# Two transformer layers: attention, HGRN recurrence, expert feed-forward, pooling mixer

A Trainium2 kernel in raw Bass, and a series of changes to it. Each change is traced through the code, then its result is given.

The kernel runs 512 tokens of width 1024 through two layers, with buffers placed by hand through `at(name, off, shape)`, so that later tensors reuse the bytes of earlier ones. Weights arrive in units through `Stream`, which splits each unit into a high and a low F32R part; the matmuls add high-by-high, high-by-low and low-by-high products. Each engine has its own instruction list and one counting semaphore. `op` returns a token of semaphore and count, and later instructions name the tokens on which they wait. `Banks` hands out the eight PSUM banks together with the tokens of their last users, and Python generators interleave the phases by yielding between pieces of emitted work.

## The inputs

The reference program's inputs, by name, type and shape:

~~~text
x: float32 [1, 512, 1024]
positions: int32 [1, 512]
norm1_w: float32 [1, 1024]
w_in: float32 [1, 1024, 4864]
q_norm_w: float32 [1, 64]
k_norm_w: float32 [1, 64]
attn_sinks: float32 [1, 8]
hgrn_lower_bounds: float32 [2, 512]
hgrn_norm_w: float32 [1, 128]
w_branch_attn: float32 [1, 512, 1024]
w_branch_hgrn: float32 [1, 512, 1024]
w_out: float32 [1, 1024, 1024]
norm2_w: float32 [1, 1024]
w_router_group: float32 [1, 1024, 4]
b_router_group: float32 [1, 4]
w_router_expert: float32 [1, 1024, 32]
b_router_expert: float32 [1, 32]
w_gate_experts: float32 [1, 32, 1024, 512]
w_up_experts: float32 [1, 32, 1024, 512]
w_down_experts: float32 [1, 32, 512, 1024]
ffn1_norm_2: float32 [1, 1024]
ffn1_w_gate_2: float32 [1, 1024, 2816]
ffn1_w_up_2: float32 [1, 1024, 2816]
ffn1_w_down_2: float32 [1, 2816, 1024]
mix_norm_2: float32 [1, 1024]
w_in_2: float32 [1, 1024, 2048]
q_norm_2: float32 [1, 64]
k_norm_2: float32 [1, 64]
rel_bias_2: float32 [1, 8, 257]
pool_w_2: float32 [1, 4, 128, 128]
pool_scale_2: float32 [1, 512]
w_out_2: float32 [1, 1024, 1024]
ffn2_norm_2: float32 [1, 1024]
ffn2_w_gate_2: float32 [1, 1024, 2816]
ffn2_w_up_2: float32 [1, 1024, 2816]
ffn2_w_down_2: float32 [1, 2816, 1024]
final_norm_2: float32 [1, 1024]
~~~

## The kernel

This version passes the check below. Parts that the changes do not touch are left out, as marked.

~~~python
from contextlib import ExitStack
import concourse.bass as bass
from concourse import mybir
ALU = mybir.AluOpType
ACT = mybir.ActivationFunctionType
AX = mybir.AxisListType
F32 = mybir.dt.float32
F32R = mybir.dt.float32r
I32 = mybir.dt.int32
U32 = mybir.dt.uint32
T, D, NB = 512, 1024, 4
EPS = 1e-6
WIN = 64
NE = 32
FF = 512
DFF = 2816
NEG = -1e30
CW = {}
_o = 0
for _n, _w in (("ident", 128), ("ustrict", 128), ("ones", 128), ("fold", 64), ("iota", WIN), ("cmask", 128),
               ("rc16", 64), ("e64", 32), ("step8", 8), ("dec8", 8), ("invf", 8)):
    CW[_n] = (_o, _w)
# ... lines 23 to 25 left out
NMASK = 8 * 128
class Eng:
    def __init__(self, sem):
        self.sem, self.n, self.seen, self.items = sem, 0, {}, []
    def op(self, fn, *deps, inc=True):
        waits = self.waits(deps)
        if inc:
            self.n += 1
        self.items.append(("op", waits, fn, (self.sem, 1) if inc else None))
        return (self.sem, self.n) if inc else None
    def dma(self, fn, slot, *deps):
# ... lines 37 to 59 left out
class Banks:
# ... lines 61 to 65 left out
    def span(self, lo, hi):
        self.lo, self.hi, self.at = lo, hi, lo
    def take(self, n=1):
        for _ in range(16):
            b = self.at
            if b % n == 0 and b + n <= self.hi and not any(self.held[b:b + n]):
                break
            self.at = self.at + 1 if self.at + 1 < self.hi else self.lo
        else:
            raise ValueError("no bank is free")
        self.at = b + n if b + n < self.hi else self.lo
        return self.hold(b, n)
    def hold(self, b, n=1):
# ... lines 79 to 81 left out
        return b, [self.free[b + i] for i in range(n)]
    def give(self, b, tok, n=1):
        for i in range(n):
            self.free[b + i] = tok
            self.held[b + i] = False
class Stream:
# ... lines 88 to 100 left out
    def load_to(self, j):
        while self.loaded < min(j, self.fence):
# ... lines 103 to 108 left out
            self.loaded += 1
    def split_to(self, j):
        while self.split < min(j, self.fence):
            self.split_hi()
            self.split_lo()
# ... lines 114 to 136 left out
    def ahead(self, i):
        if i == 0 and self.split < min(self.taken + 1, self.fence):
            self.split_hi()
        if i == 1 and self.rounded:
            self.split_lo()
    def take(self, key):
        u = self.taken
        assert self.plan[u][0] == key, (self.plan[u][0], key)
        self.split_to(u + (1 if self.spread else self.nh))
        self.taken += 1
        _, _, kc, n = self.plan[u]
        h = self.hi[u % self.nh][:, 0:kc * n].rearrange("p (k n) -> p k n", k=kc)
        l = self.lo[u % self.nh][:, 0:kc * n].rearrange("p (k n) -> p k n", k=kc)
        return u, h, l, self.sp[u]
    def done(self, u, tok):
        self.dn[u] = tok
    def raw_end(self, i):
        return self.sp[max(u for u in range(-self.nr, len(self.plan)) if u % self.nr == i)]
    def hl_end(self, i):
        return self.dn[max(u for u in range(-self.nh, len(self.plan)) if u % self.nh == i)]
# ... lines 157 to 162 left out
class G:
    pass
def make_plan_moe(I):
    plan = []
    def gu(e):
# ... lines 168 to 178 left out
FCUTS = [(0, 512), (512, 1024), (1024, 1408)]
# ... lines 180 to 190 left out
INP = [("qa", 0, 512), ("kv", 512, 768), ("qh", 768, 1280), ("gh", 2304, 2816), ("fh", 1280, 1792), ("ih", 1792, 2304),
# ... lines 192 to 209 left out
def program(nc, I, out):
# ... lines 211 to 214 left out
    KB = 1024
    ring = base
    arena = base + 64 * KB
    def at(name, off, shape, dt=F32):
        n = 4
        for s in shape[1:]:
            n *= s
        o = arena + int(off * KB)
        assert o % 32 == 0 and o + n <= end, (name, off, n, end - arena)
        return nc.alloc_sbuf_tensor_at(name, shape, dt, offset=o)
    with ctx:
        def sem(name):
            return ctx.enter_context(nc.semaphore(name))
        def slot(name):
            return [sem(name), 0]
        PS = ctx.enter_context(nc.psum_tensor("PS", [128, 8, 512], F32))
# ... lines 231 to 236 left out
        zsp = nc.dram_tensor("zsp", [16, 128, 512], F32)
        x_sb = at("x_sb", 0, [128, NB, D])
        C1 = at("C1", 16, [128, NC1])
        SM = at("SM", 19.25, [128, 176])
        def cst(n):
            o, w = CW[n]
            return C1[:, o:o + w]
# ... lines 244 to 253 left out
        PI = at("PI", 20.0625, [128, 8], I32)
# ... lines 255 to 266 left out
        pool = lambda *a, **k: g.pool.op(*a, **k)
        def mm(o, l, r, st, sp, *deps, inc=False):
            return pe(lambda e: e.matmul(o, l, r, start=st, stop=sp), *deps, inc=inc)
        def tr(o, i, *deps, inc=False):
            return pe(lambda e: e.transpose(o, i, ident), *deps, inc=inc)
        def tt(o, a, b, op, *deps, on=dve):
            return on(lambda e: e.tensor_tensor(o, a, b, op), *deps)
        def ts(o, a, s1, s2, op0, op1, *deps, on=dve):
            if op1 is None:
                return on(lambda e: e.tensor_scalar(o, a, s1, None, op0), *deps)
            return on(lambda e: e.tensor_scalar(o, a, s1, s2, op0, op1), *deps)
        def stt(o, a, s, b, op0, op1, *deps):
            return dve(lambda e: e.scalar_tensor_tensor(out=o, in0=a, scalar=s, in1=b, op0=op0, op1=op1), *deps)
        def af(o, i, f, *deps, scale=1.0, bias=0.0, acc=None):
            if acc is not None:
                return act(lambda e: e.activation(o, i, f, bias=bias, scale=scale, accum_out=acc), *deps)
            return act(lambda e: e.activation(o, i, f, bias=bias, scale=scale), *deps)
        def red(o, i, op, *deps):
            return dve(lambda e: e.tensor_reduce(o, i, AX.X, op), *deps)
        def cp(o, i, *deps):
            return dve(lambda e: e.tensor_copy(o, i), *deps)
        def acp(o, i, *deps):
            return act(lambda e: e.copy(o, i), *deps)
        def rcp(o, i, *deps):
            return dve(lambda e: e.reciprocal(o, i), *deps)
        def bc(a, axis, shape):
            return a.unsqueeze(axis).broadcast_to(shape)
        def hilo(h, l, src, *deps):
            a = acp(h, src, *deps)
            b = tt(l, src, h.bitcast(F32), ALU.subtract, a, *deps)
            return [a, b]
        M1 = at("M1", 21, [128, NC2])
        MK = at("MK", 24, [128, NMASK], U32)
        WQK = at("WQK", 28, [128, 10, 64])
        HNW = at("HNW", 30.5, [128, 128])
        POS = at("POS", 31, [128, 4], I32)
        def cdma(dst, src, s=None):
            return g.sp.dma(lambda e: e.dma_start(dst, src), s or s_const)
        s_first = slot("s_first")
# ... lines 306 to 321 left out
        def norm_steps(xs, x_done, xs_read, order=(0, 1, 2, 3)):
            for tb in order:
                c = slice(tb, tb + 1)
                a = af(xs[:, tb, :], x_sb[:, tb, :], ACT.Square, x_done[tb], xs_read, acc=ss4[:, c])
                b = ts(ms4[:, c], ss4[:, c], 1.0 / D, EPS, ALU.mult, ALU.add, a)
                b = af(sd4[:, c], ms4[:, c], ACT.Sqrt, b)
                yield tb, [rcp(rs4[:, c], sd4[:, c], b), a]
        def transposed(xs, scaled, evac, order=(0, 1, 2, 3)):
            fr = {c: g.banks.hold(c)[1] for c in range(8)}
            for tb in order:
                for c in range(8):
                    t = tr(PS[:, c, tb * 128:tb * 128 + 128], xs[:, tb, c * 128:c * 128 + 128], scaled[tb],
                           fr[c] if tb == order[0] else None, t_c0, inc=tb == order[3])
                    if tb == order[3]:
                        fr[c] = t
            for c in range(8):
                g.banks.give(c, evac(c, fr[c]))
        def norm_t(xs, wcol, th, tl, x_done, xs_read, t_read, st, order=(0, 1, 2, 3)):
            scaled = {}
            for tb, r in norm_steps(xs, x_done, xs_read, order):
                scaled[tb] = ts(xs[:, tb, :], x_sb[:, tb, :], rs4[:, tb:tb + 1], None, ALU.mult, None, r)
            st.split_to(st.taken + 2)
            toks = []
            def evac(c, t):
                h = af(th[:, c, :], PS[:, c, :], ACT.Copy, t, t_c0, t_read, scale=wcol[:, c:c + 1])
                l = stt(tl[:, c, :], PS[:, c, :], wcol[:, c:c + 1], th[:, c, :].bitcast(F32), ALU.mult, ALU.subtract,
                        h, t_read)
                toks.append([h, l])
                return [h, l]
            transposed(xs, scaled, evac, order)
            return toks
        def dense_steps(st, key, nu, orient, xh, xl, xdeps, nbk, evac):
            k0 = 0
            for ui in range(nu):
                u, h, l, tok = st.take(key)
                kc = h.shape[1]
                for i in range(nbk):
                    n = h.shape[2] if orient == "a" else 512
                    fr = g.banks.hold(i)[1] if ui == 0 else None
                    o = PS[:, i, 0:n]
                    for kk in range(kc):
                        k = k0 + kk
                        s0 = ui == 0 and kk == 0
                        s1 = ui == nu - 1 and kk == kc - 1
                        dp = [tok, fr if s0 else None, xdeps[k]]
                        if orient == "a":
                            xa, xb = xh[:, k, i * 128:i * 128 + 128], xl[:, k, i * 128:i * 128 + 128]
                            mm(o, xa, h[:, kk, :], s0, False, dp)
                            mm(o, xa, l[:, kk, :], False, False)
                            t = mm(o, xb, h[:, kk, :], False, s1, inc=kk == kc - 1)
                        else:
                            wh, wl = h[:, kk, i * 128:i * 128 + 128], l[:, kk, i * 128:i * 128 + 128]
                            mm(o, wh, xh[:, k, :], s0, False, dp)
                            mm(o, wh, xl[:, k, :], False, False)
                            t = mm(o, wl, xh[:, k, :], False, s1, inc=kk == kc - 1)
                    if i == nbk - 1:
                        st.done(u, t)
                    if ui == nu - 1:
                        g.banks.give(i, evac(i, i, t))
                    g.last = t
                    if st.spread:
                        st.ahead(i)
                    yield 1
                k0 += kc
# ... lines 386 to 427 left out
        RP = at("RP", 31.125, [128, 4, 8])
        ANG, KF, CS, SN = (at(n, 128 + 0.125 * i, [128, 4, 8]) for i, n in enumerate(("ANG", "KF", "CSt", "SNt")))
        COS, SIN = at("COS", 31.25, [128, 4, 8]), at("SIN", 31.375, [128, 4, 8])
        KI = at("KI", 128.5, [128, 4, 8], I32)
        PF = at("PF", 128.625, [128, 4])
# ... lines 433 to 457 left out
        QS = at("QS", 31.5, [128, 40])
        amask = M1[:, 0:256]
        SS = at("SS", 31.75, [128, 40])
        t_at = []
        def attention():
# ... lines 463 to 478 left out
            R = [at(f"R{i}", 80 + 1.25 * i, [128, 4, 10, 8]) for i in range(4)]
# ... lines 480 to 513 left out
            def scores(it):
                n, j = it // 2, it % 2
                W = 256 if n else 128
                k0 = (n - 1) * 128 if n else 0
                s = sA[it % 2][:, :, 0:W]
                c = SS[:, 20 * (it % 2):20 * (it % 2) + 20]
                mx, es, l, nm = c[:, 0:4], c[:, 4:8], c[:, 8:12], c[:, 12:16]
                b, fr = g.banks.take(2)
                for par in range(2):
                    for jj in range(2):
                        pr = 2 * j + jj
                        t = mm(PS[:, b + par, jj * 256:jj * 256 + W], qT[par * 64:par * 64 + 64, pr, n * 128:n * 128 + 128],
                               kT[par * 64:par * 64 + 64, j, k0:k0 + W], True, True, t_qT, fr, inc=jj == 1)
                pv = PS[:, b:b + 2, :].rearrange("p b (c w) -> p (b c) w", w=256)[:, :, 0:W]
                so = sink[:, 4 * j:4 * j + 4].rearrange("p (c e) -> p e c", e=2)
                t = stt(s, pv, 0.125, bc(amask[:, 256 - W:256], 1, [128, 4, W]), ALU.mult, ALU.add, t, t_c,
                        t_sfree[it % 2])
                g.banks.give(b, t, 2)
                t2 = red(mx, s, ALU.max, t)
                t2 = tt(mx.rearrange("p (e c) -> p e c", e=2), mx.rearrange("p (e c) -> p e c", e=2), so, ALU.max, t2)
                t4 = tt(es.rearrange("p (e c) -> p e c", e=2), so, mx.rearrange("p (e c) -> p e c", e=2), ALU.subtract, t2)
                t3 = ts(nm, mx, -1.0, None, ALU.mult, None, t2)
                te = [af(s[:, q, :], s[:, q, :], ACT.Exp, t3, t, bias=nm[:, q:q + 1], acc=l[:, q:q + 1]) for q in range(4)]
                te.append(af(es, es, ACT.Exp, t4))
                return n, j, W, s, c, te
            def weights(st_):
                n, j, W, s, c, te = st_
                it = 2 * n + j
                t5 = tt(c[:, 8:12], c[:, 8:12], c[:, 4:8], ALU.add, te)
                t5 = rcp(c[:, 16:20], c[:, 8:12], t5)
                return tt(s, s, bc(c[:, 16:20], 2, [128, 4, W]), ALU.mult, t5, te)
            def turned(st_, t6):
                n, j, W, s, c, te = st_
                it = 2 * n + j
                ev = []
                for kb in range(W // 128):
                    b, fr = g.banks.take()
                    for hh in range(4):
                        t = tr(PS[:, b, hh * 128:hh * 128 + 128], s[:, hh, kb * 128:kb * 128 + 128], t6, fr, inc=hh == 3)
                    a = acp(pTb[it % 2][:, kb, :, :].rearrange("p h q -> p (h q)"), PS[:, b, :], t, t_pT[it % 2])
                    g.banks.give(b, a)
                    ev.append(a)
                t_sfree[it % 2] = ev
                return ev
            def values(st_, ev):
                n, j, W, s, c, te = st_
                it, nkb = 2 * n + j, W // 128
# ... lines 561 to 615 left out
        def hgrn():
            E = [at("E0", 96, [128, T]), at("E1", 98, [128, T])]
            QE = [at("QE0", 100, [128, T]), at("QE1", 102, [128, T])]
            KE = [at("KE0", 104, [128, T]), at("KE1", 106, [128, T])]
            AT = [at("AT0", 108, [128, T]), at("AT1", 110, [128, T])]
            ho = at("ho", 112, [128, 4, NB, 128])
            St = at("St", 120, [128, 128])
            QB = at("QB", 120.5, [128, T])
            KN = at("KN", 122.5, [128, 3, 128])
            TK = nc.alloc_sbuf_tensor_at("TK", [128, T], F32, offset=spare)
# ... lines 626 to 684 left out
            def tail(h):
                AH = AT[h % 2]
                b3 = bb[:, h, :]
                tb0 = [scans[h], kks[h]]
                t1 = af(QB[:, :], b3, ACT.Exp, tb0, s_free[0])
                bv = b3.rearrange("p (n w) -> p n w", w=128)
                t = tt(TK[:, :].rearrange("p (n w) -> p n w", w=128), bv, bv[:, :, 127:128].broadcast_to([128, 4, 128]),
                       ALU.subtract, tb0, s_free[1])
                t = af(TK[:, :], TK[:, :], ACT.Exp, t, scale=-1.0)
                te = af(eb[:, :], bv[:, :, 127], ACT.Exp, tb0, s_free[3])
                t1 = tt(QB[:, :], QB[:, :], qh[:, h, :], ALU.mult, t1, on=pool)
                t = tt(TK[:, :], TK[:, :], kh[:, h, :], ALU.mult, t, on=pool)
                t_tk.append(t)
                gv = gs[:, :, h * 128:h * 128 + 128]
                t_gs.append(tt(gv, gv, bc(HNW[:, :], 1, [128, NB, 128]), ALU.mult, t_gs, t_c, on=pool))
                yield 1
                yield 1
                b, fr = g.banks.take()
                for c in range(3):
                    t2 = tr(PS[:, b, c * 128:c * 128 + 128], TK[:, c * 128:c * 128 + 128], t, fr, inc=c == 2)
                a = acp(KN[:, :, :].rearrange("p c k -> p (c k)"), PS[:, b, 0:384], t2, s_free[2])
                g.banks.give(b, a)
                yield 1
                bo, fro = g.banks.take()
                tS = s_free[3]
                for c in range(4):
                    o = PS[:, bo, c * 128:c * 128 + 128]
                    v = vh[:, c, h * 128:h * 128 + 128]
                    if c < 3:
                        b, fr = g.banks.take()
                        t3 = mm(PS[:, b, 0:128], KN[:, c, :], v, True, True, a, t_vh, fr, inc=True)
                    t = mm(o, AH[:, c * 128:c * 128 + 128], v, True, c == 0, tA[h % 2], t_vh, fro, inc=c == 0)
# ... lines 717 to 736 left out
                t4 = af(hs, hs, ACT.Exp, t4, scale=-0.5)
                a = tt(ho[:, h, :, :], ho[:, h, :, :], gs[:, :, h * 128:h * 128 + 128], ALU.mult, a, tsq, t_gs, on=pool)
                yield 1
                a = tt(ho[:, h, :, :], ho[:, h, :, :], bc(hs, 2, [128, NB, 128]), ALU.mult, a, t4)
                yield 1
                b, fr = g.banks.take()
                for c in range(4):
                    t2 = tr(PS[:, b, c * 128:c * 128 + 128], ho[:, h, c, :], a, fr, inc=c == 3)
                x = hilo(hTh[:, h, :], hTl[:, h, :], PS[:, b, :], t2, scans[h], kks[h], tE, tQ, tK, s_free)
                g.banks.give(b, x)
                g.t_hT.append(x)
                t_ho.append([a, t2])
                yield 1
            t_tk = []
            todo = [(h, lv) for h in range(4) for lv in range(8)]
            tails = []
            td, sc, pr = {}, {}, {}
            for i in range(len(todo) + 3):
                if 0 <= i - 1 < len(todo):
                    sc[i - 1] = scaled(*todo[i - 1], (i - 1) % 2, td.get(i - 1))
                if i < len(todo) and todo[i][1] < 7:
                    td[i] = decay(*todo[i], i % 2)
                if 0 <= i - 2 < len(todo):
                    pr[i - 2] = products(*todo[i - 2], (i - 2) % 2, *sc[i - 2])
                if i >= 3:
                    place(*todo[i - 3], *pr[i - 3])
                    if todo[i - 3][1] == 7:
                        tails.append(tail(todo[i - 3][0]))
                for q in list(tails):
                    next(q, None)
                yield 1
            g.hgrn_levels = [tE, tQ, tK, t_tk]
            for q in tails:
                yield from q
            g.hgrn_end = [t_ho, g.t_hT, tE, tQ, tK, tA, s_free, t_gs]
            g.hTh, g.hTl = hTh, hTl
        aTh, aTl = at("aTh", 96, [128, 4, T], F32R), at("aTl", 80, [128, 4, T], F32R)
        mTh, mTl = at("mTh", 32, [128, 8, T], F32R), at("mTl", 48, [128, 8, T], F32R)
        zr = [[at(f"zr{c}{i}", o[i // 4] + 2 * (i % 4), [128, 512]) for i in range(8)]
              for c, o in enumerate(((40, 56), (112, 120)))]
        s_zr = [[slot(f"s_zr{c}{i}") for i in range(8)] for c in range(2)]
        t_aT, t_mT, ta_, zl = [], [], {}, {}
        t_z0 = [[], []]
        def branch_loads(c):
            for i in range(4):
                for w in range(2):
                    q = 2 * i + w
                    t = g.pool.dma(lambda e, q=q, w=w, i=i: e.dma_start(zr[c][q][:, :], zsp[8 * w + 4 * c + i, :, :]),
                                   s_zr[c][q], t_z, t_z0[c])
                    zl[c, q] = t
        def ev_ba(c):
            def f(i, b, t):
                for q in (2 * i, 2 * i + 1):
                    zl[c, q] = af(zr[c][q][:, :], zr[c][q][:, :], ACT.Sigmoid, zl[c, q])
                z = zr[c][2 * i]
                ta_[c, i] = tt(z[:, :], z[:, :], PS[:, b, :], ALU.mult, t, zl[c, 2 * i])
                return ta_[c, i]
            return f
        def ev_bh(c):
            def f(i, b, t):
                z0, z1 = zr[c][2 * i][:, :], zr[c][2 * i + 1][:, :]
                a = tt(z1, z1, PS[:, b, :], ALU.mult, t, zl[c, 2 * i + 1])
                s = tt(z0, z0, z1, ALU.add, a, ta_[c, i])
                t_mT.append(hilo(mTh[:, 4 * c + i, :], mTl[:, 4 * c + i, :], z0, s, t_z0[0], t_mT if c else None))
                return a
            return f
        def branch_a():
            assert g.hgrn_levels
            t_z0[0].append(g.last)
            branch_loads(0)
            for c in range(4):
                t_aT.append(hilo(aTh[:, c, :], aTl[:, c, :], attnT[:, c, :], t_attn, g.hgrn_levels))
            yield from dense_steps(st, ("ba", 0), 1, "b", aTh, aTl, t_aT, 4, ev_ba(0))
        inproj.append(branch_a())
        g.hgrn_levels = None
        st.spread = True
        interleave(inproj, chain(attention(), hgrn()))
        st.spread = False
# ... lines 815 to 817 left out
        WR = at("WR", 29, [128, 8, 36])
        BR = at("BR", 30.25, [128, 36])
# ... lines 820 to 840 left out
        hn = at("hn", 32, [128, NB, D])
        hnT = at("hnT", 48, [128, 8, T])
        hnh, hnl = at("hnh", 64, [128, NB, D], F32R), at("hnl", 80, [128, NB, D], F32R)
        Lg = at("Lg", 102, [128, 4, 36])
        moe_free = [t_wo, g.t_hT, t_aT, t_mT, g.hgrn_end]
        t_hn = [stt(hn[:, tb, :], x_sb[:, tb, :], rs4[:, tb:tb + 1], n2b[:, :], ALU.mult, ALU.mult, r, t_r)
                for tb, r in norm_steps(hn, t_x2, moe_free)]
        t_hT2 = []
        def ev_hnT(c, t):
            t_hT2.append((cp if c % 2 else acp)(hnT[:, c, :], PS[:, c, :], t, moe_free))
            return t_hT2[-1]
        transposed(hn, t_hn, ev_hnT)
        bl = [g.banks.take() for _ in range(NB)]
        t_lg = []
        for k in range(8):
            for tb in range(NB):
                b, fr = bl[tb]
                t = mm(PS[:, b, 0:36], hnT[:, k, tb * 128:tb * 128 + 128], WR[:, k, :], k == 0, k == 7, t_hT2[k], t_r, fr,
                       inc=k == 7)
                if k == 7:
                    t_lg.append(tt(Lg[:, tb, :], PS[:, b, 0:36], BR[:, :], ALU.add, t, t_r))
                    g.banks.give(b, t_lg[tb])
        t_hs = []
        for tb in range(NB):
            a = acp(hnh[:, tb, :], hn[:, tb, :], t_hn, moe_free)
            t_hs.append([a, tt(hnl[:, tb, :], hn[:, tb, :], hnh[:, tb, :].bitcast(F32), ALU.subtract, a, on=pool)])
        mraw = [raw[3], rawx, raw[0], raw[1], raw[2]]
        mhi, mlo = hi + [hix], lo + [lox]
        mst = Stream(g, wplan2, mslots, mraw, mhi, mlo, 0.375,
                     [[g.hgrn_end, t_attn, t_z], [g.hgrn_end, t_attn, t_gs]] + [st.raw_end(i) for i in range(3)],
                     [st.hl_end(0), st.hl_end(1), [moe_free, t_hn, t_attn, t_z]])
        mst.split_to(3)
        OU = at("OU", 142.5, [128, 256], F32R)
        t_ou = [cp(OU[:, 0:128], ones, t_c), cp(OU[:, 128:256], cst("ustrict"), t_c)]
        RT = at("RT", 103, [128, 1600])
        ro = [0]
        def rt(n):
            o = ro[0]
            ro[0] += n
            assert ro[0] <= 1600
            return RT[:, o:o + n]
        lg, le = Lg[:, :, 0:4], Lg[:, :, 4:36].rearrange("p b (g j) -> p b g j", g=4)
        def first_max(v, n, t, dec):
            m = rt(4)
            eq, s = rt(4 * n).rearrange("p (b n) -> p b n", b=4), rt(4)
            t1 = red(m, v, ALU.max, t)
            t2 = tt(eq, v, bc(m, 2, [128, 4, n]), ALU.is_equal, t1)
            t2 = tt(eq, eq, bc(dec, 1, [128, 4, n]), ALU.mult, t2)
            t2 = red(s, eq, ALU.max, t2)
            t2 = tt(eq, eq, bc(s, 2, [128, 4, n]), ALU.is_equal, t2)
            return m, eq, t1, t2
        dec8 = cst("dec8")
        gm, g1h, tgm, tg = first_max(lg, 4, t_lg, dec8[:, 4:8])
        ls = rt(128).rearrange("p (b g j) -> p b g j", b=4, g=4)
        lsel = rt(32).rearrange("p (b j) -> p b j", b=4)
        t = tt(ls, le, bc(g1h, 3, [128, 4, 4, 8]), ALU.mult, tg)
        t = red(lsel, ls.rearrange("p b g j -> p b j g"), ALU.add, t)
        m1, o1, tm1, to1 = first_max(lsel, 8, t, dec8)
        l2 = rt(32).rearrange("p (b j) -> p b j", b=4)
        t = stt(l2, o1, -3e38, lsel, ALU.mult, ALU.add, to1)
        m2, o2, tm2, to2 = first_max(l2, 8, t, dec8)
        O = [rt(128).rearrange("p (b g j) -> p b g j", b=4, g=4) for _ in range(2)]
        t_o = [tt(O[k], bc(g1h, 3, [128, 4, 4, 8]), bc(o, 2, [128, 4, 4, 8]), ALU.mult, tg, tt_)
               for k, (o, tt_) in enumerate(((o1, to1), (o2, to2)))]
        Of = [o.rearrange("p b g j -> p b (g j)") for o in O]
        M = at("M", 31, [128, 4, 32], F32R)
        t_m = tt(M[:, :, :], Of[0], Of[1], ALU.add, t_o, moe_free)
        b, fr = g.banks.take()
        for tb in range(NB):
            for q in range(tb + 1):
                t = mm(PS[:, b, tb * 32:tb * 32 + 32], OU[:, 0:128] if q < tb else OU[:, 128:256], M[:, q, :], q == 0, q == tb,
                       t_m, t_ou, fr, inc=q == tb)
        for q in range(NB):
            t = mm(PS[:, b, 128:160], OU[:, 0:128], M[:, q, :], q == 0, q == 3, inc=q == 3)
        cnt = rt(32)
        WE = at("WE", 116, [128, 256])
        rkm = WE[:, 0:128].rearrange("p (b e) -> p b e", b=4)
        t_rkm = stt(rkm, PS[:, b, 0:128].rearrange("p (b e) -> p b e", b=4), 1.0, M[:, :, :].bitcast(F32), ALU.add, ALU.mult, t, t_m)
        S = [at(f"S{i}", 137.5 + 2 * i, [128, NB, 2, WIN], F32R) for i in range(2)]
        def choose(i, t_rkm, t_read):
            return tt(S[i % 2][:, :, :, :], bc(rkm[:, :, 2 * i:2 * i + 2], 3, [128, NB, 2, WIN]),
                      cst("iota").unsqueeze(1).unsqueeze(1).broadcast_to([128, NB, 2, WIN]), ALU.is_equal, t_rkm, t_read)
        t_S0 = choose(0, t_rkm, [moe_free, t_attn])
        t_n = cp(cnt, PS[:, b, 128:160], t)
        g.banks.give(b, [t_rkm, t_n])
        dlg, gsum = rt(16).rearrange("p (b n) -> p b n", b=4), rt(4)
        t = tt(dlg, lg, bc(gm, 2, [128, 4, 4]), ALU.subtract, tgm)
        t = af(dlg, dlg, ACT.Exp, t)
        t = red(gsum, dlg, ALU.add, t)
        t_pg = rcp(gsum, gsum, t)
        e2, den = rt(4), rt(4)
        t = tt(e2, m2, m1, ALU.subtract, tm1, tm2)
        t = af(e2, e2, ACT.Exp, t)
# ... lines 934 to 939 left out
        t = red(mxn, cnt, ALU.max, t_n)
        t = ts(stp, cst("step8"), mxn, None, ALU.is_lt, None, t, t_c)
        t = red(pf, stp, ALU.add, t)
        t_P = cp(PI[:, 0:1], pf, t)
        we = WE[:, 128:256].rearrange("p (b e) -> p b e", b=4)
        t0_ = [tt(Of[k], Of[k], bc(gwv[:, :, k], 2, [128, 4, 32]), ALU.mult, t_gw, t_o, t_m, t3) for k in range(2)]
        t_we = tt(we, Of[0], Of[1], ALU.add, t0_)
        t_rt = [t_we, t_P, t_lg, t_rkm]
        XG = [at(f"XG{i}", 32 + 8 * i, [128, 8, 2, 2, WIN], F32R) for i in range(2)]
        GS = [at(f"GS{i}", 48 + 2 * i, [128, 512]) for i in range(2)]
        US = [at(f"US{i}", 52 + 2 * i, [128, 512]) for i in range(2)]
        HT = [at(f"HT{i}", 56 + 2 * i, [128, 4, 2, WIN], F32R) for i in range(2)]
        SG, HF = at("SG", 60, [128, 256]), at("HF", 61, [128, 256])
        GR = at("GR", 62, [128, 512])
        YT = at("YT", 133.5, [128, D])
        YH = [at(f"YH{i}", 96 + 4 * i, [128, D], F32R) for i in range(2)]
        YL = [at(f"YL{i}", 104 + 4 * i, [128, D], F32R) for i in range(2)]
        ST = [at(f"ST{i}", o, [128, NB, 128], F32R) for i, o in enumerate((112, 114, 29, 141.5))]
        NP = NE // 2
        def experts(st, t0, t_rkm, t_we, x_done, first=None):
            tS, tXG, tGS, tHT = [None] * 2, [None] * 2, [None] * 2, [None] * 2
            tST, tY, tYH, tws = [None] * 4, None, [None] * 2, [None] * 4
            tGR = tSG = None
            xg, xt = {}, {(tb, c): x_done[tb] for tb in range(NB) for c in range(2)}
            ready = {}
            def gather(i):
                nonlocal tGR
                p = i % 2
                if i >= NE // 2:
                    return
                t = first if first and i == 0 else choose(i, t_rkm, [tS[p], t0])
                xg[i] = ev = []
                yield
                for c4 in range(2):
                    b, fr = g.banks.take()
                    for tb in range(NB):
                        sv = S[p][:, tb, :, :].rearrange("p e s -> p (e s)")
                        for src in (hnh, hnl):
                            t2 = mm(PS[:, b, :], sv, src[:, tb, c4 * 512:c4 * 512 + 512], tb == 0 and src is hnh,
                                    tb == 3 and src is hnl, t, t_hs, fr, inc=tb == 3 and src is hnl)
                    a = acp(GR[:, :], PS[:, b, :], t2, tGR, t0)
                    g.banks.give(b, a)
                    yield
                    b, fr = g.banks.take()
                    for c in range(4):
                        t2 = tr(PS[:, b, c * 128:c * 128 + 128], GR[:, c * 128:c * 128 + 128], a, fr, inc=c == 3)
                    tGR = t2
                    xv = PS[:, b, :].rearrange("p (c e s) -> p c e s", c=4, e=2)
                    xh, xl = (XG[p][:, 4 * c4:4 * c4 + 4, :, hl, :] for hl in range(2))
                    h = acp(xh, xv, t2, tXG[p], t0)
                    l = tt(xl, xv, xh.bitcast(F32), ALU.subtract, h, t2, tXG[p], t0)
                    g.banks.give(b, [h, l])
                    ev.extend([h, l])
                    yield
                sv = [S[p][:, tb, :, :].rearrange("p e s -> p (e s)").bitcast(F32) for tb in range(NB)]
                b, fr = g.banks.take()
                for tb in range(NB):
                    t2 = tr(PS[:, b, tb * 128:tb * 128 + 128], sv[tb], t, fr, inc=tb == 3)
                a = acp(ST[i % 4][:, :, :].rearrange("p b t -> p (b t)"), PS[:, b, :], t2, tST[i % 4], t0)
                g.banks.give(b, a)
                b, fr = g.banks.take()
                for tb in range(NB):
                    t2 = mm(PS[:, b, 0:2], sv[tb], we[:, tb, 2 * i:2 * i + 2], tb == 0, tb == 3, t, t_we, fr, inc=tb == 3)
                tS[p] = t2
                w = [cp(ws[64 * e:64 * e + 64, i % 4:i % 4 + 1], PS[64 * e:64 * e + 64, b, e:e + 1], t2, tws[i % 4])
                     for e in range(2)]
                g.banks.give(b, w)
                marks[i] = [a, w]
                yield
            fold_in, marks = {}, {}
            def product(kind, e, dst, cpy):
                p, q = (e // 2) % 2, e % 2
                b, fr = g.banks.take()
                for ui in range(2):
                    u, h, l, tok = st.take((kind, e))
                    for kk in range(4):
                        k = 4 * ui + kk
                        xw = XG[p][:, k, q, :, :].rearrange("p a s -> p (a s)")
                        mm(PS[:, b, :], xw, h[:, kk, :], k == 0, False, tok, xg[e // 2], fr)
                        t = mm(PS[:, b, :], xw, l[:, kk, :], False, k == 7, inc=kk == 3)
                    st.done(u, t)
                    st.split_to(u + 1 + st.nh)
                a = cpy(dst[:, :], PS[:, b, :], t, tGS[q], t0)
                g.banks.give(b, a)
                tXG[p] = t
                return a
            def gate(e):
                fold_in[e] = [product("g", e, GS[e % 2], acp)]
            def up_(e):
                fold_in[e].append(product("u", e, US[e % 2], cp))
            def act_fold(e):
                nonlocal tSG
                q = e % 2
                b, fr = g.banks.take()
                for o, src in ((0, GS[q]), (256, US[q])):
                    for j in range(4):
                        t = mm(PS[:, b, o + j * 64:o + j * 64 + 64], src[:, j * 128:j * 128 + 128], fold, True, True,
                               fold_in[e], fr, t_c, inc=j == 3)
                tGS[q] = t
                a = af(SG[:, :], PS[:, b, 0:256], ACT.Silu, t, tSG, t0)
                tSG = m = tt(HF[:, :], SG[:, :], PS[:, b, 256:512], ALU.mult, a)
                g.banks.give(b, [a, m])
                hv = HF[:, :].rearrange("p (j s) -> p j s", j=4)
                a = cp(HT[q][:, :, 0, :], hv, m, tHT[q])
                l = tt(HT[q][:, :, 1, :], hv, HT[q][:, :, 0, :].bitcast(F32), ALU.subtract, a, tHT[q])
                return [a, l]
            def down(e, th):
                q, y = e % 2, YT
                r0, r1 = (0, 64) if q == 0 else (64, 0)
                outs = []
                for c in range(2):
                    b, fr = g.banks.take()
                    u, h, l, tok = st.take(("d", e))
                    for j in range(4):
                        hw = HT[q][:, j, :, :].rearrange("p a s -> p (a s)")
# ... lines 1055 to 1129 left out
        def lsem(n):
            s = sem(n)
            lsems.append(s)
            return s
        loop = tuple(Eng(lsem("l_" + n)) for n in engs)
        g.pe, g.act, g.dve, g.pool, g.sp = loop
        g.banks = Banks()
        lw = [[lsem(f"l_w{i}"), 0] for i in range(5)]
        keep = (t_c, t_c0, t_hs)
        t_c = t_c0 = t_hs = None
        lst = Stream(g, make_plan_moe(I), lw, mraw, mhi, mlo, 0.375)
        experts(lst, None, ts(rkm, rkm, -float(WIN), None, ALU.add, None), None, [None] * NB)
        t_c, t_c0, t_hs = keep
        bar = [sem(f"bar{i}") for i in range(4)]
        for q, lq, n in zip(main, loop, engs):
            q.items.append(("loop", q.waits([t_P]), lq.items, n))
        g.pe, g.act, g.dve, g.pool, g.sp = main
        g.banks = main_banks
        st = Stream(g, wplan3, wslots, raw, hi, lo, 0.0, [mst.raw_end(i) for i in (2, 3, 4, 0)],
                    [mst.hl_end(0), mst.hl_end(1)])
        st.load_to(4)
        s_small = [mst.raw_end(1), t_lg, t_r]
        s_b = slot("s_b")
        FNB = at("FNB", 128, [128, D])
# ... lines 1154 to 1198 left out
        QW = at("QW", 21, [128, 2, 64])
        QS2 = at("QS2", 21.5, [128, 64])
        S4 = at("S4", 21.75, [128, 32])
        PW = at("PW", 22, [128, 4, 128])
# ... lines 1203 to 1211 left out
        def ev_nat(dst, toks, f):
            def ev(i, b, t):
                a = f(dst[:, i, :], PS[:, b, :], t, t_f1)
                toks.append(a)
# ... lines 1216 to 1230 left out
        def wo_steps(tb):
            for c in range(2):
                fr = g.banks.hold(c)[1]
                for half in range(2):
# ... lines 1235 to 1250 left out
                    yield 1
        def qk_norm(w, src, tk):
            t_ss, qs = [], QS2[:, 32 * w:32 * w + 32]
            for i in range(NB):
# ... lines 1255 to 1266 left out
            return t_n
        def qk_turn(src, dst, t_n):
            for j in range(4):
                b, fr = g.banks.take()
# ... lines 1271 to 1276 left out
        def mixer2():
# ... lines 1278 to 1285 left out
            def scores(n):
                qb, j = 3 - n // 2, n % 2
                W = (qb + 1) * 128
                Wn = min(W, 256)
                Wf = W - Wn
                b, fr = g.banks.hold(4, 4)
                for hh in range(4):
                    h = 4 * j + hh
                    p0 = (h % 2) * 64
                    t = mm(PS[:, b + hh, 0:W], q2T[p0:p0 + 64, h // 2, qb * 128:qb * 128 + 128], k2T[p0:p0 + 64, h // 2, 0:W],
                           True, True, t_qk, fr, inc=hh == 3)
                s = s2[n % 2][:, :, 0:W]
                t1 = stt(s[:, :, Wf:W], PS[:, b:b + 4, Wf:W], 0.125, Bt[:, 4 * j:4 * j + 4, 256 - Wn:256], ALU.mult, ALU.add,
                         t, t_bt, t_sf[n % 2])
                t2 = None
                if Wf:
                    t2 = stt(s[:, :, 0:Wf], PS[:, b:b + 4, 0:Wf], 0.125, bc(bfar[:, 4 * j:4 * j + 4], 2, [128, 4, Wf]),
                             ALU.mult, ALU.add, t, t_sf[n % 2])
                g.banks.give(b, [t1, t2], 4)
                c = S4[:, 16 * (n % 2):16 * (n % 2) + 16]
                t3 = red(c[:, 0:4], s, ALU.max, t1, t2, t_b, t_sf[n % 2])
                t3 = ts(c[:, 4:8], c[:, 0:4], -1.0, None, ALU.mult, None, t3)
                te = [af(s[:, q, :], s[:, q, :], ACT.Exp, t3, t1, t2, bias=c[:, 4 + q:5 + q], acc=c[:, 8 + q:9 + q])
                      for q in range(4)]
                return n, qb, j, s, c, te, t
            def weights(sc):
                n, qb, j, s, c, te, _ = sc
                W = (qb + 1) * 128
                t = rcp(c[:, 12:16], c[:, 8:12], te)
                return [tt(s[:, q, :], s[:, q, :], c[:, 12 + q:13 + q].broadcast_to([128, W]), ALU.mult, t, te)
                        for q in range(4)]
            def turned(sc, t):
                n, qb, j, s, c, te, _ = sc
                ev = []
                for kb in range(qb + 1):
                    b, fr = g.banks.take()
                    for hh in range(4):
                        t2 = tr(PS[:, b, hh * 128:hh * 128 + 128], s[:, hh, kb * 128:kb * 128 + 128], t[hh], fr, inc=hh == 3)
                    a = acp(P2[n % 2][kb][:, :, :].rearrange("p h q -> p (h q)"), PS[:, b, :], t2, t_pf[n % 2])
                    g.banks.give(b, a)
                    ev.append(a)
                t_sf[n % 2] = ev
                return ev
            def values(sc, ev):
                n, qb, j, s, c, te, _ = sc
                b, fr = g.banks.take()
# ... lines 1332 to 1349 left out
            for gi in range(4):
                cur, t = up[:, gi, :], [t_u2, t_p]
                for k in range(gi + 1):
                    d = 1 << k
                    nx = W0[k % 2]
                    t = tt(nx[:, 16:16 + T], cur[:, 16:16 + T], cur[:, 16 - d:16 - d + T], ALU.add, t, z, tc2, on=pool)
                    cur = nx
                t2 = ts(dd[gi][:, :], cur[:, 16:16 + T], 1.0 / (2 << gi), None, ALU.mult, None, t, t_qk, on=pool)
                t2 = tt(dd[gi][:, 0:16], cur[:, 16:32], cst("rc16")[:, gi * 16:gi * 16 + 16], ALU.mult, t, t2, on=pool)
                tc2 = tt(dd[gi][:, :], dd[gi][:, :], up[:, gi, 16:16 + T], ALU.subtract, t2, on=pool)
                td.append(tc2)
            yield 2
            tw = weights(sc[0])
            sc[1] = scores(1)
            ev[0] = turned(sc[0], tw)
            yield 2
            tw = weights(sc[1])
            sc[2] = scores(2)
            ev[1] = turned(sc[1], tw)
            yield 100
            g.in2_end = g.last
            g.banks.span(2, 4)
            tw = weights(sc[2])
            sc[3] = scores(3)
            for gi in range(4):
                b, fr = g.banks.take()
                t = mm(PS[:, b, :], PW[:, gi, :], dd[gi][:, :], True, True, td[gi], t_b, fr, inc=True)
                h = af(pTh[:, gi, :], PS[:, b, :], ACT.Copy, t, g.in2_end, scale=psc[:, gi:gi + 1])
                l = stt(pTl[:, gi, :], PS[:, b, :], psc[:, gi:gi + 1], pTh[:, gi, :].bitcast(F32), ALU.mult, ALU.subtract, h,
                        g.in2_end)
                g.banks.give(b, [h, l])
                t_pool.append([h, l])
            values(sc[0], ev[0])
            split_out()
            wst.split_to(2)
            values(sc[1], ev[1])
            ev[2] = turned(sc[2], tw)
            wst.split_to(4)
            main2.append(wo_steps(3))
            yield 1
            for n in range(4, 10):
                if n - 1 < 8:
                    tw = weights(sc[n - 1])
                if n < 8:
                    sc[n] = scores(n)
                values(sc[n - 2], ev[n - 2])
                if n % 2:
# ... lines 1397 to 1402 left out
        def split_out():
            nonlocal wst
            wst = Stream(g, wplan4, wslots, raw, whi, rawr, 0.5, [st.raw_end(i) for i in range(4)],
                         [st.hl_end(i % 2) for i in range(4)])
# ... lines 1407 to 1508 left out
NAMES = ["x", "w_in", "hgrn_norm_w", "w_branch_attn", "w_branch_hgrn", "w_out", "norm2_w", "w_gate_experts",
         "w_up_experts", "w_down_experts", "ffn1_w_gate_2", "ffn1_w_up_2", "ffn1_w_down_2", "w_in_2", "q_norm_2", "k_norm_2",
         "pool_w_2", "w_out_2", "ffn2_w_gate_2", "ffn2_w_up_2", "ffn2_w_down_2", "final_norm_2"]
def kernel(**inputs):
# ... lines 1513 to 1538 left out
    I = {n: nc.dram_tensor("in_" + n, a.shape, mybir.dt.from_np(a.dtype), kind="ExternalInput").ap()
         for n, a in arrays.items()}
    out = nc.dram_tensor("out_0", (1, T, D), F32, kind="ExternalOutput").ap()
# ... lines 1542 to 1545 left out
~~~

## The check

Each version is built for the chip and then run in the instruction-level simulator with its race detector on. The run must end, and the outputs must be finite and agree with the reference within bounds. A version can fail by a data race (a PSUM bank conflict among them), a semaphore race, a deadlock, NaN or inf, wrong values, a read of memory that it has not written, or a refusal by the build. The simulator fills memory that was never written with NaN and refuses most reads of bytes that still belong to an earlier tile.

## Change 1, to the kernel above

This one passes the check and is taken as given; a later change starts from it.

~~~diff
--- before.py
+++ after.py
@@ -866,7 +866,7 @@
             t_hs.append([a, tt(hnl[:, tb, :], hn[:, tb, :], hnh[:, tb, :].bitcast(F32), ALU.subtract, a, on=pool)])
         mraw = [raw[3], rawx, raw[0], raw[1], raw[2]]
         mhi, mlo = hi + [hix], lo + [lox]
-        mst = Stream(g, wplan2, mslots, mraw, mhi, mlo, 0.375,
+        mst = Stream(g, wplan2, mslots, mraw, mhi, mlo, 0.4375,
                      [[g.hgrn_end, t_attn, t_z], [g.hgrn_end, t_attn, t_gs]] + [st.raw_end(i) for i in range(3)],
                      [st.hl_end(0), st.hl_end(1), [moe_free, t_hn, t_attn, t_z]])
         mst.split_to(3)
@@ -1137,7 +1137,7 @@
         lw = [[lsem(f"l_w{i}"), 0] for i in range(5)]
         keep = (t_c, t_c0, t_hs)
         t_c = t_c0 = t_hs = None
-        lst = Stream(g, make_plan_moe(I), lw, mraw, mhi, mlo, 0.375)
+        lst = Stream(g, make_plan_moe(I), lw, mraw, mhi, mlo, 0.4375)
         experts(lst, None, ts(rkm, rkm, -float(WIN), None, ALU.add, None), None, [None] * NB)
         t_c, t_c0, t_hs = keep
         bar = [sem(f"bar{i}") for i in range(4)]
~~~

## Change 2, to the kernel above

~~~diff
--- before.py
+++ after.py
@@ -850,16 +850,13 @@
             t_hT2.append((cp if c % 2 else acp)(hnT[:, c, :], PS[:, c, :], t, moe_free))
             return t_hT2[-1]
         transposed(hn, t_hn, ev_hnT)
-        bl = [g.banks.take() for _ in range(NB)]
-        t_lg = []
-        for k in range(8):
-            for tb in range(NB):
-                b, fr = bl[tb]
-                t = mm(PS[:, b, 0:36], hnT[:, k, tb * 128:tb * 128 + 128], WR[:, k, :], k == 0, k == 7, t_hT2[k], t_r, fr,
-                       inc=k == 7)
-                if k == 7:
-                    t_lg.append(tt(Lg[:, tb, :], PS[:, b, 0:36], BR[:, :], ALU.add, t, t_r))
-                    g.banks.give(b, t_lg[tb])
+        b, fr = g.banks.take()
+        for tb in range(NB):
+            for k in range(8):
+                t = mm(PS[:, b, tb * 36:tb * 36 + 36], hnT[:, k, tb * 128:tb * 128 + 128], WR[:, k, :], k == 0, k == 7,
+                       t_hT2, t_r, fr, inc=k == 7)
+        t_lg = tt(Lg[:, :, :], PS[:, b, 0:144].rearrange("p (b n) -> p b n", b=4), bc(BR[:, :], 1, [128, 4, 36]), ALU.add, t, t_r)
+        g.banks.give(b, t_lg)
         t_hs = []
         for tb in range(NB):
             a = acp(hnh[:, tb, :], hn[:, tb, :], t_hn, moe_free)
~~~

The change computes the router logits of all four token blocks in one PSUM bank, with `k` as the inner loop, and adds the bias with one instruction into `Lg`. Two things are to be checked: whether each block's eight matmuls finish accumulating before another block's start flag touches bank `b`, and whether the last `t` covers all four column ranges that the single `tt` reads.

`transposed(hn, t_hn, ev_hnT)` calls `evac` for all eight `c` before it returns, so `t_hT2` holds eight tokens and every `mm` names all of them and `fr`. With `k` innermost, block `tb` issues its eight matmuls into columns `tb * 36` to `tb * 36 + 36`, from `k == 0` to `k == 7`, before the next block's start. The Trainium skill's page "PSUM — Partial Sum Buffer" says that a start clears the written bits of the bank and keeps the data. At that moment block `tb` has no addition left, so its sums stay.

The ranges fill 144 of 512 columns. `inc=k == 7` counts once per block, and `t` ends as the token of `tb = 3`. The skill's page "TensorE: Matmul & The Clock Gate" has matmuls end in program order, so this count covers all four blocks. The `tt` reads `[128, 4, 36]`, the shape of `Lg` and of the broadcast `BR`, and `g.banks.give(b, t_lg)` frees the bank on that read. Later users pass `t_lg` as a dependency, where one token now stands for four.

Verdict: it passes the check.

Result: the version passed the check.

## Change 3, on top of change 2

~~~diff
--- before.py
+++ after.py
@@ -866,9 +866,7 @@
         mst = Stream(g, wplan2, mslots, mraw, mhi, mlo, 0.375,
                      [[g.hgrn_end, t_attn, t_z], [g.hgrn_end, t_attn, t_gs]] + [st.raw_end(i) for i in range(3)],
                      [st.hl_end(0), st.hl_end(1), [moe_free, t_hn, t_attn, t_z]])
-        mst.split_to(3)
-        OU = at("OU", 142.5, [128, 256], F32R)
-        t_ou = [cp(OU[:, 0:128], ones, t_c), cp(OU[:, 128:256], cst("ustrict"), t_c)]
+        mst.split_to(2)
         RT = at("RT", 103, [128, 1600])
         ro = [0]
         def rt(n):
@@ -900,15 +898,15 @@
         t_o = [tt(O[k], bc(g1h, 3, [128, 4, 4, 8]), bc(o, 2, [128, 4, 4, 8]), ALU.mult, tg, tt_)
                for k, (o, tt_) in enumerate(((o1, to1), (o2, to2)))]
         Of = [o.rearrange("p b g j -> p b (g j)") for o in O]
-        M = at("M", 31, [128, 4, 32], F32R)
-        t_m = tt(M[:, :, :], Of[0], Of[1], ALU.add, t_o, moe_free)
+        M = rt(128).rearrange("p (b e) -> p b e", b=4)
+        t_m = tt(M, Of[0], Of[1], ALU.add, t_o)
         b, fr = g.banks.take()
         for tb in range(NB):
             for q in range(tb + 1):
-                t = mm(PS[:, b, tb * 32:tb * 32 + 32], OU[:, 0:128] if q < tb else OU[:, 128:256], M[:, q, :], q == 0, q == tb,
-                       t_m, t_ou, fr, inc=q == tb)
+                t = mm(PS[:, b, tb * 32:tb * 32 + 32], ones if q < tb else cst("ustrict"), M[:, q, :], q == 0, q == tb,
+                       t_m, fr, inc=q == tb)
         for q in range(NB):
-            t = mm(PS[:, b, 128:160], OU[:, 0:128], M[:, q, :], q == 0, q == 3, inc=q == 3)
+            t = mm(PS[:, b, 128:160], ones, M[:, q, :], q == 0, q == 3, inc=q == 3)
         cnt = rt(32)
         WE = at("WE", 116, [128, 256])
         rkm = WE[:, 0:128].rearrange("p (b e) -> p b e", b=4)
@@ -946,8 +944,8 @@
         GS = [at(f"GS{i}", 48 + 2 * i, [128, 512]) for i in range(2)]
         US = [at(f"US{i}", 52 + 2 * i, [128, 512]) for i in range(2)]
         HT = [at(f"HT{i}", 56 + 2 * i, [128, 4, 2, WIN], F32R) for i in range(2)]
-        SG, HF = at("SG", 60, [128, 256]), at("HF", 61, [128, 256])
-        GR = at("GR", 62, [128, 512])
+        SG = [at(f"SG{i}", 60 + i, [128, 256]) for i in range(2)]
+        HF = [at(f"HF{i}", 62 + i, [128, 256]) for i in range(2)]
         YT = at("YT", 133.5, [128, D])
         YH = [at(f"YH{i}", 96 + 4 * i, [128, D], F32R) for i in range(2)]
         YL = [at(f"YL{i}", 104 + 4 * i, [128, D], F32R) for i in range(2)]
@@ -956,38 +954,31 @@
         def experts(st, t0, t_rkm, t_we, x_done, first=None):
             tS, tXG, tGS, tHT = [None] * 2, [None] * 2, [None] * 2, [None] * 2
             tST, tY, tYH, tws = [None] * 4, None, [None] * 2, [None] * 4
-            tGR = tSG = None
             xg, xt = {}, {(tb, c): x_done[tb] for tb in range(NB) for c in range(2)}
             ready = {}
             def gather(i):
-                nonlocal tGR
                 p = i % 2
                 if i >= NE // 2:
                     return
                 t = first if first and i == 0 else choose(i, t_rkm, [tS[p], t0])
                 xg[i] = ev = []
                 yield
-                for c4 in range(2):
-                    b, fr = g.banks.take()
-                    for tb in range(NB):
-                        sv = S[p][:, tb, :, :].rearrange("p e s -> p (e s)")
-                        for src in (hnh, hnl):
-                            t2 = mm(PS[:, b, :], sv, src[:, tb, c4 * 512:c4 * 512 + 512], tb == 0 and src is hnh,
-                                    tb == 3 and src is hnl, t, t_hs, fr, inc=tb == 3 and src is hnl)
-                    a = acp(GR[:, :], PS[:, b, :], t2, tGR, t0)
-                    g.banks.give(b, a)
-                    yield
-                    b, fr = g.banks.take()
-                    for c in range(4):
-                        t2 = tr(PS[:, b, c * 128:c * 128 + 128], GR[:, c * 128:c * 128 + 128], a, fr, inc=c == 3)
-                    tGR = t2
-                    xv = PS[:, b, :].rearrange("p (c e s) -> p c e s", c=4, e=2)
-                    xh, xl = (XG[p][:, 4 * c4:4 * c4 + 4, :, hl, :] for hl in range(2))
-                    h = acp(xh, xv, t2, tXG[p], t0)
-                    l = tt(xl, xv, xh.bitcast(F32), ALU.subtract, h, t2, tXG[p], t0)
-                    g.banks.give(b, [h, l])
-                    ev.extend([h, l])
-                    yield
+                for hl, src in ((0, hnh), (1, hnl)):
+                    for c4 in range(2):
+                        b, fr = g.banks.take()
+                        for c in range(4):
+                            cc = 4 * c4 + c
+                            for tb in range(NB):
+                                t2 = mm(PS[:, b, c * 128:c * 128 + 128], src[:, tb, cc * 128:cc * 128 + 128],
+                                        S[p][:, tb, :, :].rearrange("p e s -> p (e s)"), tb == 0, tb == 3,
+                                        t, t_hs, fr, inc=c == 3 and tb == 3)
+                        f = acp if c4 else cp
+                        for e in range(2):
+                            a = f(XG[p][:, 4 * c4:4 * c4 + 4, e, hl, :],
+                                  PS[:, b, :].rearrange("p (c e s) -> p c e s", c=4, e=2)[:, :, e, :], t2, tXG[p], t0)
+                            ev.append(a)
+                        g.banks.give(b, ev[-2:])
+                        yield
                 sv = [S[p][:, tb, :, :].rearrange("p e s -> p (e s)").bitcast(F32) for tb in range(NB)]
                 b, fr = g.banks.take()
                 for tb in range(NB):
@@ -1025,7 +1016,6 @@
             def up_(e):
                 fold_in[e].append(product("u", e, US[e % 2], cp))
             def act_fold(e):
-                nonlocal tSG
                 q = e % 2
                 b, fr = g.banks.take()
                 for o, src in ((0, GS[q]), (256, US[q])):
@@ -1033,10 +1023,10 @@
                         t = mm(PS[:, b, o + j * 64:o + j * 64 + 64], src[:, j * 128:j * 128 + 128], fold, True, True,
                                fold_in[e], fr, t_c, inc=j == 3)
                 tGS[q] = t
-                a = af(SG[:, :], PS[:, b, 0:256], ACT.Silu, t, tSG, t0)
-                tSG = m = tt(HF[:, :], SG[:, :], PS[:, b, 256:512], ALU.mult, a)
+                a = af(SG[q][:, :], PS[:, b, 0:256], ACT.Silu, t, t0)
+                m = tt(HF[q][:, :], SG[q][:, :], PS[:, b, 256:512], ALU.mult, a)
                 g.banks.give(b, [a, m])
-                hv = HF[:, :].rearrange("p (j s) -> p j s", j=4)
+                hv = HF[q][:, :].rearrange("p (j s) -> p j s", j=4)
                 a = cp(HT[q][:, :, 0, :], hv, m, tHT[q])
                 l = tt(HT[q][:, :, 1, :], hv, HT[q][:, :, 0, :].bitcast(F32), ALU.subtract, a, tHT[q])
                 return [a, l]
~~~

The change drops `OU` and `GR`, keeps `M` in `RT` as float32, gathers straight into transposed layout, doubles `SG` and `HF`, and splits two units early instead of three. Two things are to be checked: whether writes of `SG[q]` and `HF[q]` follow their readers from two experts earlier without `tSG`, and whether `ev` covers every part of `XG[p]` that `product` reads.

For expert `e`, Silu into `SG[q]` waits on `t`, the fold matmuls, and these wait on `fold_in[e]`, whose second entry is the vector copy of `up_(e)`. `US[q]` is one buffer per parity, so `act_fold(e - 2)` is issued before `up_(e)` refills it, an order that the diff leaves alone. The readers of `SG[q]` and `HF[q]` from expert `e - 2` therefore stand earlier on the vector queue than that copy. `self.n` counts every vector instruction, so the copy's token includes them. Silu follows them, and the `HF[q]` multiply follows Silu through `a`. The four 1 KB buffers fill 60 to 64, between `HT` and `hnh`.

`XG[p]` holds 8 × 2 × 2 × 64 = 2048 columns. The loops over `hl`, `c4` and `e` make eight copies of 4 × 64 = 256 columns, and each token goes into `ev`. The last is appended before the fifth `yield`, where the old body's last `ev.extend` stood. `product` waits on `xg[e // 2]`, which is that list, so all 2048 columns are covered.

Verdict: it passes the check.

Result: the version passed the check.

## Change 4, on top of change 1

~~~diff
--- before.py
+++ after.py
@@ -340,7 +340,7 @@
             scaled = {}
             for tb, r in norm_steps(xs, x_done, xs_read, order):
                 scaled[tb] = ts(xs[:, tb, :], x_sb[:, tb, :], rs4[:, tb:tb + 1], None, ALU.mult, None, r)
-            st.split_to(st.taken + 2)
+            st.split_to(st.taken + 1)
             toks = []
             def evac(c, t):
                 h = af(th[:, c, :], PS[:, c, :], ACT.Copy, t, t_c0, t_read, scale=wcol[:, c:c + 1])
@@ -692,13 +692,13 @@
                        ALU.subtract, tb0, s_free[1])
                 t = af(TK[:, :], TK[:, :], ACT.Exp, t, scale=-1.0)
                 te = af(eb[:, :], bv[:, :, 127], ACT.Exp, tb0, s_free[3])
-                t1 = tt(QB[:, :], QB[:, :], qh[:, h, :], ALU.mult, t1, on=pool)
+                yield 1
+                t1 = tt(QB[:, :], QB[:, :], qh[:, h, :], ALU.mult, t1)
                 t = tt(TK[:, :], TK[:, :], kh[:, h, :], ALU.mult, t, on=pool)
                 t_tk.append(t)
+                yield 1
                 gv = gs[:, :, h * 128:h * 128 + 128]
                 t_gs.append(tt(gv, gv, bc(HNW[:, :], 1, [128, NB, 128]), ALU.mult, t_gs, t_c, on=pool))
-                yield 1
-                yield 1
                 b, fr = g.banks.take()
                 for c in range(3):
                     t2 = tr(PS[:, b, c * 128:c * 128 + 128], TK[:, c * 128:c * 128 + 128], t, fr, inc=c == 2)
@@ -766,6 +766,8 @@
                     next(q, None)
                 yield 1
             g.hgrn_levels = [tE, tQ, tK, t_tk]
+            for c in range(4):
+                t_aT.append(hilo(aTh[:, c, :], aTl[:, c, :], attnT[:, c, :], t_attn, g.hgrn_levels))
             for q in tails:
                 yield from q
             g.hgrn_end = [t_ho, g.t_hT, tE, tQ, tK, tA, s_free, t_gs]
@@ -804,8 +806,6 @@
             assert g.hgrn_levels
             t_z0[0].append(g.last)
             branch_loads(0)
-            for c in range(4):
-                t_aT.append(hilo(aTh[:, c, :], aTl[:, c, :], attnT[:, c, :], t_attn, g.hgrn_levels))
             yield from dense_steps(st, ("ba", 0), 1, "b", aTh, aTl, t_aT, 4, ev_ba(0))
         inproj.append(branch_a())
         g.hgrn_levels = None
@@ -1361,17 +1361,16 @@
             yield 2
             tw = weights(sc[0])
             sc[1] = scores(1)
+            yield 2
             ev[0] = turned(sc[0], tw)
-            yield 2
             tw = weights(sc[1])
             sc[2] = scores(2)
+            yield 2
             ev[1] = turned(sc[1], tw)
             yield 100
             g.in2_end = g.last
             g.banks.span(2, 4)
-            tw = weights(sc[2])
-            sc[3] = scores(3)
-            for gi in range(4):
+            def pooled(gi):
                 b, fr = g.banks.take()
                 t = mm(PS[:, b, :], PW[:, gi, :], dd[gi][:, :], True, True, td[gi], t_b, fr, inc=True)
                 h = af(pTh[:, gi, :], PS[:, b, :], ACT.Copy, t, g.in2_end, scale=psc[:, gi:gi + 1])
@@ -1379,6 +1378,12 @@
                         g.in2_end)
                 g.banks.give(b, [h, l])
                 t_pool.append([h, l])
+            pooled(0)
+            pooled(1)
+            tw = weights(sc[2])
+            sc[3] = scores(3)
+            pooled(2)
+            pooled(3)
             values(sc[0], ev[0])
             split_out()
             wst.split_to(2)
~~~

The change moves yields in `tail` and `mixer2`, puts the `QB` product on the vector engine, emits the `aTh`/`aTl` copies in `hgrn`, and reorders the pooling matmuls. Two things are to be checked: whether `t_tk` holds every head's `kh` product token when those copies are emitted, and whether `t_sf[0]` holds the tokens from `turned(sc[0])` when `scores(2)` overwrites `s2[0]`.

`range(len(todo) + 3)` ends at `i = 34`. On that trip `todo[31]`, head 3 at level 7, is placed, its tail is appended, and `next(q, None)` advances it once. The first `yield 1` of `tail` now stands right after `te`, before the `kh` product, so head 3 stops there. `t_tk` then holds three tokens, for heads 0 to 2.

After the loop `hgrn` emits four `hilo` pairs that write all of `aTh` and `aTl`, waiting on that `t_tk`. Only the later `yield from q` issues head 3's gpsimd read of `kh[:, h, :]`. `t_tk` holds the tokens of `tail`'s reads of `kh`, and the copies wait on it because they take over the bytes of `kh`: `E0` to `QE1` fill the bytes of `aTh`, 96 to 104, while `kh` is live, so `kh` lies under `aTl`. No wait orders head 3's read against the `aTl` subtractions in either direction, so it reads `kh` from bytes that have passed to `aTl`. On a chip the product could take low parts of attention values.

In `mixer2`, `ev[0] = turned(sc[0], tw)` still precedes `sc[2] = scores(2)` and sets `t_sf[n % 2] = ev`, so `s2[0]` is guarded. The fault lies in `hgrn`.

Verdict: it reads memory that it has not written, or goes out of bounds.

Result: the version read memory that it had not written, or went out of bounds.

~~~text
RuntimeError: Attempt to read data for sbuf tensor kh_98 (id: 55) accessed memory that's potentially conflicting with
  - aTl_102 (line 224, 
~~~

## Change 5, on top of change 3

~~~diff
--- before.py
+++ after.py
@@ -340,7 +340,7 @@
             scaled = {}
             for tb, r in norm_steps(xs, x_done, xs_read, order):
                 scaled[tb] = ts(xs[:, tb, :], x_sb[:, tb, :], rs4[:, tb:tb + 1], None, ALU.mult, None, r)
-            st.split_to(st.taken + 2)
+            st.split_to(st.taken + 1)
             toks = []
             def evac(c, t):
                 h = af(th[:, c, :], PS[:, c, :], ACT.Copy, t, t_c0, t_read, scale=wcol[:, c:c + 1])
@@ -692,13 +692,17 @@
                        ALU.subtract, tb0, s_free[1])
                 t = af(TK[:, :], TK[:, :], ACT.Exp, t, scale=-1.0)
                 te = af(eb[:, :], bv[:, :, 127], ACT.Exp, tb0, s_free[3])
-                t1 = tt(QB[:, :], QB[:, :], qh[:, h, :], ALU.mult, t1, on=pool)
+                if h < 3:
+                    yield 1
+                t1 = tt(QB[:, :], QB[:, :], qh[:, h, :], ALU.mult, t1)
                 t = tt(TK[:, :], TK[:, :], kh[:, h, :], ALU.mult, t, on=pool)
-                t_tk.append(t)
+                if h == 3:
+                    g.hgrn_levels = [tE, tQ, tK, t]
+                    for c in range(4):
+                        t_aT.append(hilo(aTh[:, c, :], aTl[:, c, :], attnT[:, c, :], t_attn, g.hgrn_levels))
+                yield 1
                 gv = gs[:, :, h * 128:h * 128 + 128]
                 t_gs.append(tt(gv, gv, bc(HNW[:, :], 1, [128, NB, 128]), ALU.mult, t_gs, t_c, on=pool))
-                yield 1
-                yield 1
                 b, fr = g.banks.take()
                 for c in range(3):
                     t2 = tr(PS[:, b, c * 128:c * 128 + 128], TK[:, c * 128:c * 128 + 128], t, fr, inc=c == 2)
@@ -910,7 +914,7 @@
         cnt = rt(32)
         WE = at("WE", 116, [128, 256])
         rkm = WE[:, 0:128].rearrange("p (b e) -> p b e", b=4)
-        t_rkm = stt(rkm, PS[:, b, 0:128].rearrange("p (b e) -> p b e", b=4), 1.0, M[:, :, :].bitcast(F32), ALU.add, ALU.mult, t, t_m)
+        t_rkm = stt(rkm, PS[:, b, 0:128].rearrange("p (b e) -> p b e", b=4), 1.0, M, ALU.add, ALU.mult, t, t_m)
         S = [at(f"S{i}", 137.5 + 2 * i, [128, NB, 2, WIN], F32R) for i in range(2)]
         def choose(i, t_rkm, t_read):
             return tt(S[i % 2][:, :, :, :], bc(rkm[:, :, 2 * i:2 * i + 2], 3, [128, NB, 2, WIN]),
~~~

The change adds `aTh`/`aTl` copies in `tail` for the last head, removes the append to `t_tk`, moves the `QB` product to the vector engine, and passes `M` without a bitcast. Two things are to be checked: whether the `t_aT` entries that `dense_steps` waits on cover every write of `aTh` and `aTl`, and whether each `g.hgrn_levels` covers all earlier accesses to those bytes.

`tail` for head 3 now emits four `hilo` pairs and appends entries 0 to 3 of `t_aT`. `branch_a` keeps its own `for c in range(4)` loop, which writes `aTh` and `aTl` again and appends entries 4 to 7. `dense_steps` indexes `xdeps[k]` with `k` from 0 to 3, so `dp = [tok, fr if s0 else None, xdeps[k]]` names first-pass tokens only. The tensor engine may read `aTh` in `mm(o, wl, xh[:, k, :], False, s1, inc=kk == kc - 1)` while the second `acp` into that chunk is still queued. That copy waits on `t_attn` and `g.hgrn_levels`, which hold no token of these matmuls. Write and read of `aTh` are unordered, which is a data race. Both passes store the same values from `attnT`, but the race detector rejects the missing order.

The first `g.hgrn_levels` carries head 3's `kh` token; the one set after the loop holds an empty `t_tk`. The second pass follows the first on the same two queues, and the first waited on that token, so the `kh` reads are covered.

Verdict: it fails with a data race.

Result: the version failed with a data race.

~~~text
RaceCondition: Single-core race (core 0)
WRITE(aTh_101) without proper synchronization with prior op READ(aTh_101) which is PE instruction #1310, but this WRITE is only synchronized with PE instructions through #1307.
Prior Instruction I-13415 :  PE Matmult out=[dt.float32@PS_set:[[4096, 128], [1, 512]]] in=[dt.float32r@aTh_101_set:[[2048, 128], [1, 512]], dt.float32r@lo0_55_set:[[2048, 128], [1, 128]]] start_tensor_calc=False stop_tensor_calc=False tile_size=(128, 128) tile_position=(0, 0) 
Current Instruction I-2678 : ACT TensorCopy out=[dt.float32r@aTh_101_set:[[2048, 128], [1, 512]]] in=[dt.float32@attnT_81_set:[[2048, 128], [1, 512]]]  update:S[s_act]++1
~~~
